# A change to a kernel

A Trainium2 kernel in raw Bass. Each change is traced through the code before it is run; then its result is given, and at the end why.

## The inputs

From the reference program:

~~~python
D_MODEL = 1024
BATCH = 1
SEQ = 512
DEPTH = 2
DEC_BATCH = 8
DEC_SEQ = 1
PAST_LEN = 2048
PAGE_SIZE = 128
N_A_LAYERS = DEPTH // 2
N_B_LAYERS = DEPTH - N_A_LAYERS
D_FF = 2816
HG_HEADS = 8
HG_DK = D_MODEL // HG_HEADS
HG_DV = D_MODEL // HG_HEADS
HG_CHUNK = 64
MLA_HEADS = 8
QK_NOPE = 128
QK_ROPE = 64
V_HEAD = 128
KV_RANK = 256
Q_RANK = 384
ROPE_THETA = 10000.0
Q_BLOCK = 128
EPS = 1e-6
SM_SCALE = (QK_NOPE + QK_ROPE) ** -0.5
kernel_name = 'hgrn2_mla_yoco_macaron_step'
_drawn_inputs = setup_inputs
def setup_inputs(seed: int = 0) -> dict:
    key = jax.random.key(seed)
    ks = iter(jax.random.split(key, 40))
    D = D_MODEL
    n_pages = PAST_LEN // PAGE_SIZE
    n_pool = (DEC_BATCH * n_pages * 5) // 4
    def nrm(shape, scale):
        return scale * jax.random.normal(next(ks), shape, jnp.float32)
    def gain(shape):
        return 1.0 + nrm(shape, 0.02)
    page_table = jax.random.permutation(next(ks), n_pool)[: DEC_BATCH * n_pages]
    page_table = page_table.reshape(DEC_BATCH, n_pages).astype(jnp.int32)
    return {
        'x_prompt': nrm((BATCH, SEQ, D), 1.0),
        'x_sample': nrm((DEC_BATCH, DEC_SEQ, D), 1.0),
        'c_prompt': nrm((BATCH, D), 1.0),
        'c_sample': nrm((DEC_BATCH, D), 1.0),
        'state_hgrn': nrm((N_A_LAYERS, DEC_BATCH, HG_HEADS, HG_DK, HG_DV), 0.5),
        'cache_ckv': nrm((n_pool, PAGE_SIZE, KV_RANK), 1.0),
        'cache_krope': nrm((n_pool, PAGE_SIZE, QK_ROPE), 1.0),
        'page_table': page_table,
        'w_ada': nrm((DEPTH, D, 9 * D), 0.5 * D ** -0.5),
        'b_ada': nrm((DEPTH, 9 * D), 0.02),
        'g_norm': gain((DEPTH, 3, D)),
        'w_ffn_gu': nrm((DEPTH, 2, D, 2 * D_FF), D ** -0.5),
        'w_ffn_down': nrm((DEPTH, 2, D_FF, D), D_FF ** -0.5),
        'hg_w_in': nrm((N_A_LAYERS, D, 4 * D), D ** -0.5),
        'hg_lb': nrm((N_A_LAYERS + 1, D), 0.5),
        'hg_g_out': gain((N_A_LAYERS, D)),
        'hg_w_out': nrm((N_A_LAYERS, D, D), D ** -0.5),
        'kv_w_ada': nrm((D, 2 * D), 0.5 * D ** -0.5),
        'kv_b_ada': nrm((2 * D,), 0.02),
        'kv_g_norm': gain((D,)),
        'kv_w_down': nrm((D, KV_RANK + QK_ROPE), D ** -0.5),
        'kv_g_latent': gain((KV_RANK,)),
        'kv_w_uk': nrm((KV_RANK, MLA_HEADS, QK_NOPE), KV_RANK ** -0.5),
        'kv_w_uv': nrm((KV_RANK, MLA_HEADS, V_HEAD), KV_RANK ** -0.5),
        'q_w_down': nrm((N_B_LAYERS, D, Q_RANK), D ** -0.5),
        'q_g_norm': gain((N_B_LAYERS, Q_RANK)),
        'q_w_up': nrm((N_B_LAYERS, Q_RANK, MLA_HEADS, QK_NOPE + QK_ROPE), Q_RANK ** -0.5),
        'attn_w_out': nrm((N_B_LAYERS, MLA_HEADS * V_HEAD, D), (MLA_HEADS * V_HEAD) ** -0.5),
        'g_final': gain((D,)),
    }
def setup_inputs(seed=0):
    import zlib
    import numpy as np
    out = dict(_drawn_inputs(seed))
    spreads = {}
    factors = {'cache_ckv': 5.157,
     'cache_krope': 8.0,
     'g_norm': 3.114,
     'hg_g_out': 8.0,
     'kv_g_norm': 8.438,
     'kv_g_latent': 8.012,
     'q_g_norm': 8.0,
     'g_final': 2.732,
     'kv_b_ada': 2.759}
    for name, (base, spread) in spreads.items():
        noise = np.random.default_rng([zlib.crc32(name.encode()), seed]).standard_normal(out[name].shape)
        drawn = base * np.exp(spread * noise) if base else spread * noise
        out[name] = __import__('jax').numpy.asarray(drawn.astype(out[name].dtype))
    for name, factor in factors.items():
        out[name] = (out[name] * factor).astype(out[name].dtype)
    return out
~~~

## The kernel

This version passes the check below. Parts that the changes do not touch are left out, as marked.

~~~python
from contextlib import ExitStack, contextmanager
import concourse.bass as bass
from concourse import mybir
F32 = mybir.dt.float32
F32R = mybir.dt.float32r
U32 = mybir.dt.uint32
I32 = mybir.dt.int32
ALU = mybir.AluOpType
ACT = mybir.ActivationFunctionType
AX_X = mybir.AxisListType.X
P = 128
D = 1024
# ... lines 13 to 24 left out
H = 8
# ... lines 26 to 45 left out
C_L0, C_KV, C_L1 = 0, 72, 88
NMOD = 160
V_NORM, V_FINAL, V_KVN, V_LAT, V_Q, V_HG, V_LB = 0, 48, 56, 64, 66, 69, 77
NVEC = 93
# ... lines 50 to 67 left out
class Tally:
    def __init__(self):
        self.n, self.per, self.i = {}, {}, None
    def add(self, key, by=1):
        self.n[key] = self.n.get(key, 0) + by
    def at(self, key, extra=0, times=1):
        v = self.n.get(key, 0) * times + extra
        if self.i is not None and self.per.get(key, 0):
            return self.i * (self.per[key] * times) + v
        return v
    def words(self, k):
        passes = range(self.count if self.i is not None else 1)
        assert len({STREAM[k + n * self.per.get("split", 0)] for n in passes}) == 1, k
        return STREAM[k]
    @contextmanager
    def loop(self, eng, count, per):
        before = dict(self.n)
        with eng.Fori(0, count) as i:
            self.i, self.per, self.count = i, per, count
            yield i
        self.i = None
        for k in list(self.n):
            step = self.n[k] - before.get(k, 0)
# ... lines 91 to 115 stand in the diff
            ("ada", 2, 0), ("ada", 3, 0), ("comb", 0, 0), ("finish", 3, 0)]
def build(nc, a, y_prompt, y_sample, st_prompt, st_sample, ckv_prompt, kr_prompt, ckv_sample, kr_sample):
    ctx = ExitStack()
    with ctx:
        at = [(nc.sbuf_base + 63) // 64 * 64]
        def place(name, shape, dt=F32, where=None):
            words = 1
# ... lines 123 to 150 left out
        vec = place("vec", [P, NVEC])
# ... lines 152 to 161 left out
        low = place("low", [P, 2, H])
# ... lines 163 to 173 left out
        sel = place("sel", [P, H])
# ... lines 175 to 182 left out
        ql = place("ql", [P, RK, NS, H])
        qrs = place("qrs", [ROPE, NS, H])
# ... lines 185 to 192 left out
        end = nc.sbuf_usable_end
# ... lines 194 to 205 left out
        (og, gg, qs, fg, kk, vv), e3 = group(
            ar, ("og", [P, H, NT], F32), ("gg", [P, H, NT], F32), ("qs", [P, 2, NT], F32), ("fg", [P, 2, NT], F32),
            ("kk", [P, 2, NT], F32), ("vv", [P, 2, NT], F32))
        (sgs, s1), e19 = group(scr, ("sgs", [P, 2, NT], F32), ("s1", [P, NT], F32))
        sgx, s2 = sgs[:, 0, :], sgs[:, 1, :]
# ... lines 211 to 213 left out
        (o_hi, o_lo), _ = group(ar, ("o_hi", [P, H, NT], F32R), ("o_lo", [P, H, NT], F32R))
# ... lines 215 to 230 left out
        (srow, pts, ctr, ol_hi, ol_lo, qpad), e11 = group(
            scr, ("srow", [P, 512], F32), ("pts", [P, 4, P], F32), ("ctr", [P, 4, 256], F32),
            ("ol_hi", [P, RK, NS, H], F32R), ("ol_lo", [P, RK, NS, H], F32R), ("qpad", [P, 2, 4, GW], F32))
# ... lines 234 to 236 left out
        (smx, snb, ssum, qdup, dup, snew), e16 = group(
            small, ("smx", [P, NS], F32), ("snb", [P, NS], F32), ("ssum", [P, NS], F32), ("qdup", [P, NS, H], F32),
            ("dup", [ROPE, P], F32), ("snew", [GW, NS], F32))
        (tm, tnew, dm, em, den, rden, wn, wnz, wts, selw), e17 = group(
            ar, ("tm", [NS, GW], F32), ("tnew", [NS, GW], F32), ("dm", [NS, CG + 1, GW], F32),
            ("em", [NS, CG + 1, GW], F32), ("den", [NS, CG, GW], F32), ("rden", [NS, GW], F32), ("wn", [NS, GW], F32),
            ("wnz", [NS, NS, H], F32), ("wts", [P, NS], F32), ("selw", [P, NS, H], F32))
# ... lines 244 to 249 left out
        assert max(e0, e1, e3, e7, e8, e10, e12, e18) <= end, (ar, end, e0, e1, e3, e7, e8, e10, e12, e18)
# ... lines 251 to 278 left out
        chain = sem("vector_step")
# ... lines 280 to 291 left out
        head_sq = sem("head_squared")
        head_root = sem("head_root_taken")
        head_root_s = sem("head_sample_root_taken")
        head_hi = sem("head_normed")
# ... lines 296 to 401 left out
        def _(sp):
# ... lines 403 to 423 left out
            def ada(view, col, s):
                columns(view, col, D, ADA_K * s, ADA_K)
# ... lines 426 to 511 left out
        def _(pool):
# ... lines 513 to 522 left out
            pool.dma_start(vrow[V_Q:V_HG, :], rows_of(a["q_g_norm"][0])).then_inc(s_in, 16)
            pool.dma_start(vrow[V_HG:V_LB, :], rows_of(a["hg_g_out"][0])).then_inc(s_in, 16)
# ... lines 525 to 534 left out
            def head_out(h, q):
                pool.wait_ge(st_done, T.at("head", 1))
                pool.nop(nofuse=True)
                pool.dma_start(st_p_v[bass.ds(h, 1)].rearrange("a k v -> (a k) v"), st[:, 3, :]).then_inc(st_out, 16)
                pool.wait_ge(ss_done, T.at("head", 3, 2))
# ... lines 540 to 542 left out
                pool.wait_ge(st_out, T.at("head", 16, 16))
                pool.sem_inc(st_free, 1)
                pool.wait_ge(ss_out[q], T.at(f"head{q}", 16, 16))
                pool.wait_ge(outs_read, T.at("head", 1))
# ... lines 547 to 578 left out
            pool.wait_ge(o_read, H)
            for b in range(1, NS):
                pages(b)
            pool.wait_ge(st_out, 16 * H)
# ... lines 583 to 587 left out
        def _(pe):
# ... lines 589 to 612 left out
            def ada(slab):
                k0 = T.n.get("slot", 0)
                turns = LAND * (k0 // RAW + 1)
                if T.i is not None:
                    turns = T.i * (LAND * T.per["slot"] // RAW) + turns
                pe.wait_ge(landed[k0 % RAW], turns)
                if slab == 0 and (T.n.get("ada", 0) or T.i is not None):
                    pe.wait_ge(rows_copied, T.at("ada"))
                w = raw[k0 % RAW][:].rearrange("p (k n) -> p k n", k=ADA_K)
                for kk in range(ADA_K):
                    k = ADA_K * slab + kk
                    for g in range(CG):
                        mm = pe.matmul(ps[g * GW:(g + 1) * GW, 6, 0:ADA_W], scz[:, k, :],
                                       w[:, kk, g * ADA_W:(g + 1) * ADA_W], start=(k == 0), stop=(k == KD - 1),
                                       tile_position=(0, g * GW))
                mm.then_inc(slot_used, 1)
                T.add("slot")
                if slab == ADA_S - 1:
                    T.add("ada")
            def ada_comb():
                pe.wait_ge(rows_copied, T.at("ada"))
                if T.n.get("comb", 0) or T.i is not None:
                    pe.wait_ge(mods_added, T.at("comb"))
# ... lines 636 to 731 left out
            def ffn(l, j, xh, xl, hid, stats=True, beside=None):
                due = False
                for half, mn in ((0, MFA), (1, MFB)):
# ... lines 735 to 748 left out
                    for m in range(by_hand):
                        hidden(xh, xl, half == 0 and not rounds and m == 0, due and m == 0, not rounds and m == 0, stats)
                        due = due and m > 0
                    if left > by_hand:
                        with T.loop(pe, (left - by_hand) // 4, {"slot": 4, "lo": 4, "up": 4}):
# ... lines 754 to 768 left out
            def out_tile(c, k, k0):
# ... lines 770 to 775 left out
                mm = tile(c % 2, HIDDEN, hi[:, k - k0, col:col + P], lo[:, k - k0, col:col + P], o_hi[:, k, :], o_lo[:, k, :],
# ... lines 777 to 781 left out
            def second_out():
# ... lines 783 to 785 left out
                pe.wait_ge(head_hi, H)
# ... lines 787 to 792 left out
            def hgrn_step(events, q, first):
# ... lines 794 to 799 left out
                for kind, j, n in events:
# ... lines 801 to 833 left out
                    elif kind == "first_out":
                        for idx in range(j, j + n):
                            c, k = divmod(idx, 4)
                            if idx == 0:
                                pe.wait_ge(i_read, T.at("proj"))
                                pe.wait_ge(head_hi, 4)
# ... lines 840 to 844 left out
                    elif kind == "ada":
                        ada(j)
                    elif kind == "comb":
                        ada_comb()
                    elif kind == "stat":
                        pe.wait_ge(head_sq, T.at("ns", 1))
                        out, done = att()
                        pe.matmul(out, ones[:], s1[:, 0:NP], start=True, stop=True).then_inc(done, 1)
                        T.add("ns")
                    elif kind == "stats":
                        out, done = att()
                        pe.matmul(out[:, 0:NS], ones[:], s1[:, NP:NT], start=True, stop=True).then_inc(done, 1)
                    elif kind == "vt":
                        out, done = att()
                        pe.wait_ge(v_ready, T.at("head", 1))
                        pe.wait_ge(fk_done, T.at("head", 1))
                        pe.wait_ge(q_ready, T.at("head", 1))
# ... lines 862 to 864 left out
                    elif kind == "level":
                        if j:
                            pe.wait_ge(level_ready, T.at("level", j))
# ... lines 868 to 872 left out
                    elif kind == "outer":
# ... lines 874 to 878 left out
                    elif kind == "kt":
                        pe.wait_ge(level_ready, T.at("level", 8))
                        T.add("level", 8)
# ... lines 882 to 885 left out
                    elif kind == "state":
# ... lines 887 to 892 left out
                    elif kind == "out":
                        out, done = att()
                        for c in range(4):
                            s = slice(c * P, (c + 1) * P)
                            if c == 1:
                                pe.wait_ge(st_done, T.at("head", 1))
# ... lines 899 to 902 left out
                    elif kind == "outs":
                        out, done = att()
                        pe.wait_ge(ss_done, T.at("head", 3, 2))
# ... lines 906 to 908 left out
                        if j:
                            mm = pe.matmul(out[:, NS:2 * NS], ones[:], s1[:, NP:NT], start=True, stop=True)
                        mm.then_inc(done, 1)
                    elif kind == "end":
                        T.add("head")
# ... lines 914 to 928 left out
            for s in range(ADA_S):
                ada(s)
# ... lines 931 to 933 left out
            pe.transpose(ps[:, 5, 256:256 + NMOD - C_L1], brow1[:], ident[0:NMOD - C_L1, 0:NMOD - C_L1]
                         ).then_inc(start_t, 1)
            ada_comb()
            for s in range(ADA_S):
                ada(s)
            ada_comb()
# ... lines 940 to 949 stand in the diff
            second_out()
            ffn(0, 1, hn_hi, hn_lo, hidden_a)
            hi, lo = slabs(KD, 256)
            split()
            pe.wait_ge(x_upd, T.at("res", 1))
            z_end, slot_end = fresh_pair(hi, lo, hn_hi, hn_lo, True, (x_upd, T.at("res", 2)))
# ... lines 956 to 1122 left out
            pe.wait_ge(o_read, H)
            pe.wait_ge(qd_ready, 1)
            pe.matmul(ps[:, 3, 0:NS * H], dup[:], qrs[:].rearrange("p b h -> p (b h)"), start=True, stop=True
                      ).then_inc(qd_made, 1)
            def new_scores():
                for b in range(NS):
                    o = ps[0:H, 7, b:b + 1]
# ... lines 1130 to 1204 left out
            for r in range(RK):
# ... lines 1206 to 1208 left out
                for b in range(NS):
                    mm = pe.matmul(ps[:, 6, r * 64 + b * H:r * 64 + (b + 1) * H], ol_all[:, b, rp], selw[:, b, :],
# ... lines 1211 to 1215 left out
            for h in range(H):
# ... lines 1217 to 1249 left out
        def _(act):
            T = Tally()
            def split_hi():
# ... lines 1253 to 1256 left out
                if n:
                    r = k % RAW
                    turns = LAND * (k // RAW + 1)
                    if T.i is not None:
                        turns = T.i * (LAND * T.per["split"] // RAW) + turns
# ... lines 1262 to 1264 left out
            def ada(slab):
                split_hi()
                if slab == ADA_S - 1:
                    act.wait_ge(slot_used, T.at("slot", 1))
                    if T.n.get("ada", 0) or T.i is not None:
                        act.wait_ge(comb_done, T.at("ada"))
                    act.activation(rows[:], ps[:, 6, 0:ADA_W], ACT.Copy).then_inc(rows_copied, 1)
                    T.add("ada")
                T.add("slot")
# ... lines 1274 to 1280 left out
            def take_root(n, out, dst):
                act.wait_ge(stats_done, T.at("sq"))
                act.activation(two(dst), pair[out], ACT.Sqrt, scale=1.0 / (n * P), bias=eps[:, 0:1]).then_inc(root_done, 1)
# ... lines 1284 to 1291 left out
            def x_root_of():
                act.wait_ge(x_stats, T.at("xn", 1, 2))
                act.activation(root8[:], ps[:, 5, NP - HT:HT], ACT.Sqrt, scale=1.0 / D, bias=eps[:, 0:1]).then_inc(x_root_s, 1)
                act.wait_ge(x_stats, T.at("xn", 2, 2))
                act.activation(two(root[:]), pair[2], ACT.Sqrt, scale=1.0 / D, bias=eps[:, 0:1]).then_inc(x_root, 1)
                T.add("xn")
            def scaled(c, xh):
                if c == 0:
                    act.wait_ge(amod_done, T.at("norm", 1))
                    T.add("norm")
                act.activation(xh[:, c, 0:NP], x[:, c, 0:NP], ACT.Copy, scale=amod[:, c, 0:1]).then_inc(aff_done, 1)
# ... lines 1303 to 1311 left out
            def ffn(l, j, xh=None, stats=True, beside=None):
                for half, mn in ((0, MFA), (1, MFB)):
                    rounds = ADA_ROUNDS[l, j][half]
                    for n in range(rounds):
                        for m in range(ADA_S):
                            hidden(stats and half == 0 and n == 0 and m == 0)
                            ada(m)
                            if beside is not None and half == 0 and n == 0:
                                beside(m)
                    for m in range(mn - ADA_S * rounds):
                        hidden(stats and half == 0 and rounds == 0 and m == 0)
                    for c in range(KD):
                        split_hi()
                        T.add("slot")
                        if half and c % 2:
                            for n in (c - 1, c):
                                x_square(n, updated(n))
                                if xh is not None:
                                    scaled(n, xh)
                                else:
                                    act.activation(yt[:, n, :], x[:, n, :], ACT.Copy, scale=vec[:, V_FINAL + n:V_FINAL + n + 1]
                                                   ).then_inc(y_done, 1)
                    T.add("res", KD)
            def out_projection(xh):
                for c in range(0, KD, 2):
                    split_hi()
                    T.add("slot")
                    for n in (c, c + 1):
                        x_square(n, updated(n))
                        scaled(n, xh)
                T.add("res", KD)
            def second_out(xh):
                for c in range(KD):
# ... lines 1345 to 1348 left out
                    scaled(c, xh)
                T.add("res", KD)
            def hgrn_step(events, q, h):
# ... lines 1352 to 1356 left out
                for kind, j, n in events:
                    if kind in ("tiles", "fresh"):
                        if j in (0, LATE) or n == 16:
                            split_hi()
                        for c in range(4):
# ... lines 1362 to 1368 left out
                            elif c == 1:
                                act.wait_ge(f_read, T.at("proj", 1))
                                act.activation(s2, s1[:], ACT.Sigmoid, scale=-1.0, bias=bcol[:, 2:3])
                                act.activation(s1[:], s1[:], ACT.Sigmoid, bias=bcol[:, 1:2]).then_inc(f_sig, 1)
# ... lines 1373 to 1379 left out
                    elif kind == "finish" and j == 3:
# ... lines 1381 to 1384 left out
                        act.activation(sgx.unsqueeze(1), gg[:, bass.ds(hn, 1), :], ACT.Sigmoid, bias=bcol[:, 4:5]
# ... lines 1386 to 1388 left out
                        if j in (0, 24):
                            split_hi()
                        if j in (14, 28):
                            T.add("slot")
                        if j == 28:
                            T.add("res", KD)
                    elif kind == "ada":
# ... lines 1396 to 1401 stand in the diff
                                act.wait_ge(att_read[b], T.at(f"att{b}", 1))
                        act.nop(nofuse=True)
                        act.activation(s1[:].unsqueeze(1), og[:, bass.ds(h if j == 2 else h - 1, 1), :], ACT.Square
                                       ).then_inc(head_sq, 1)
                        T.add("ns")
                    elif kind == "stat":
                        src, done, count, read = att()
                        act.wait_ge(done, count)
                        act.activation(s2[:, 0:NP], src, ACT.Sqrt, scale=1.0 / P, bias=eps[:, 0:1]).then_inc(read, 1)
# ... lines 1411 to 1413 left out
                    elif kind == "stats":
                        src, done, count, read = att()
                        act.wait_ge(done, count)
                        act.activation(s2[:, NP:NT], src[:, 0:NS], ACT.Sqrt, scale=1.0 / P, bias=eps[:, 0:1]).then_inc(read, 1)
# ... lines 1418 to 1420 left out
                    elif kind == "vt":
# ... lines 1422 to 1424 left out
                    elif kind == "kt":
# ... lines 1426 to 1428 left out
                    elif kind == "outer":
                        src, done, count, read = att()
                        act.wait_ge(done, count)
                        act.wait_ge(ss_done, T.at("head", j + 1, 2))
                        for b in range(4):
                            t = NP + 4 * j + b
                            mm = act.activation(kvo[:, b, :], src[:, b * P:(b + 1) * P], ACT.Copy, scale=kk[:, q, t:t + 1])
                        mm.then_inc(read, 1)
                    elif kind == "out":
                        src, done, count, read = att()
                        act.wait_ge(done, count)
                        act.activation(og[:, bass.ds(h, 1), 0:NP], src.unsqueeze(1), ACT.Copy).then_inc(read, 1)
                    elif kind == "outs":
                        src, done, count, read = att()
                        act.wait_ge(done, count)
                        if j:
                            act.activation(s2[:, NP:NT], src[:, NS:2 * NS], ACT.Sqrt, scale=1.0 / P, bias=eps[:, 0:1]
                                           ).then_inc(head_root_s, 1)
                        act.activation(og[:, bass.ds(h, 1), NP:NT], src[:, 0:NS].unsqueeze(1), ACT.Copy).then_inc(read, 1)
# ... lines 1448 to 1450 left out
                    elif kind == "end":
                        T.add("head")
                    elif kind in ("level", "state"):
# ... lines 1454 to 1467 left out
            act.activation(vec[:], ps[:, 5, 0:NVEC], ACT.Copy).then_inc(start_c, 1)
# ... lines 1469 to 1471 left out
            act.activation(low[:, 1, :], low[:, 0, :], ACT.Sigmoid, scale=-1.0).then_inc(low_done, 1)
            act.wait_ge(low_done, 1)
            act.activation(low[:, 0, :], low[:, 0, :], ACT.Sigmoid).then_inc(low_done, 1)
            for s in range(ADA_S):
                ada(s)
            act.wait_ge(x_placed, KD + 1)
            for c in range(KD):
                scaled(c, hn_hi)
            for s in range(ADA_S):
                ada(s)
            for c in range(KD):
# ... lines 1483 to 1493 stand in the diff
            def biased(n, dst):
                act.wait_ge(z_read, n + 1)
                act.activation(dst, dst, ACT.Identity, bias=bcol[:, n % 3:n % 3 + 1]).then_inc(z_ready, 1)
            split_hi()
            x_root_of()
            split_hi()
            for c in range(4):
                scaled(c, hnb_hi)
            biased(0, z[:, 0, :])
            biased(1, z[:, 1, :])
            for c in range(4, KD):
                scaled(c, hnb_hi)
# ... lines 1506 to 1548 left out
            for hp in range(4):
# ... lines 1550 to 1570 left out
                for u in range(10):
# ... lines 1572 to 1575 left out
                    if u < 8:
# ... lines 1577 to 1582 left out
                        act.activation(pp[:, w % 3, 0:n], src[:, 0:n], ACT.Exp, bias=nb[:, w:w + 1], scale=SM_SCALE,
# ... lines 1584 to 1596 left out
            def weights(b):
                act.wait_ge(smax_done, b + 1)
                act.activation(srow[:], ps[:, 3, :], ACT.Exp, bias=snb[:, b:b + 1], scale=SM_SCALE,
# ... lines 1600 to 1615 left out
            act.activation(em[:], dm[:], ACT.Exp, scale=SM_SCALE).then_inc(rescaled, 1)
# ... lines 1617 to 1619 left out
            def copy_y(w):
# ... lines 1621 to 1624 left out
                act.activation(ynat[:, t, c] if t < 4 else yns[:, c], ps[0:n, 4 + w % 4, :], ACT.Copy,
                               scale=rtok[0:n, t, 0:1]).then_inc(y_copied[0], 1)
            act.wait_ge(y_sums, 1)
            act.activation(rtok[:, 0:4, :], ps[:, 0, 0:8].rearrange("p (t a) -> p t a", a=2), ACT.Sqrt, scale=1.0 / D,
                           bias=eps[:, 0:1])
            act.activation(rtok[0:NS, 4, :], ps[0:NS, 0, 8:10], ACT.Sqrt, scale=1.0 / D, bias=eps[0:NS, 0:1]
# ... lines 1631 to 1635 left out
        def _(dve):
            T = Tally()
            def link(ins):
                ins.then_inc(chain, 1)
                T.add("chain")
                dve.wait_ge(chain, T.at("chain"))
# ... lines 1642 to 1656 left out
            def add_mods(col):
                dve.wait_ge(comb_done, T.at("comb", 1))
                for b in range(2):
                    cols = mods[:, bass.ds(col, 8), :].rearrange("p (g b) s -> p g b s", b=2)
                    added = bias[:, bass.ds(col, 8)].rearrange("p (g b) -> p g b", b=2)
                    ins = dve.tensor_tensor(cols[:, :, b, :],
                                            ps[:, 7, b * P:(b + 1) * P].rearrange("p (g s) -> p g s", g=CG)[:, :, 0:SEQS],
                                            added[:, :, b].unsqueeze(2).broadcast_to([P, CG, SEQS]), ALU.add)
                ins.then_inc(mods_added, 1)
                T.add("comb")
# ... lines 1667 to 1669 left out
            def split_act(src, hi, lo, done=None):
                link(dve.tensor_copy(hi, src))
                ins = dve.tensor_tensor(lo, src, hi, ALU.subtract)
                if done is not None:
                    ins.then_inc(done, 1)
# ... lines 1675 to 1682 left out
            def make_gate(base, factor):
                dve.wait_ge(mods_added, T.at("comb"))
# ... lines 1685 to 1688 left out
            def factors(base, gain):
                dve.wait_ge(mods_added, T.at("comb"))
# ... lines 1691 to 1694 left out
                dve.wait_ge(amod_done, T.at("norm"))
            def shifts(base, xh, xl):
                dve.wait_ge(mods_added, T.at("comb"))
# ... lines 1698 to 1703 left out
            def scaled(c, xh, xl):
# ... lines 1705 to 1713 left out
            def norm(xh, xl):
                T.add("xn")
                dve.wait_ge(x_root_s, T.at("xn"))
                link(dve.reciprocal(rs8[:], root8[:]))
                samples(xh, xl)
                dve.wait_ge(x_root, T.at("xn"))
                dve.reciprocal(rstd[:, 0:NP], root[:, 0:NP])
                link(dve.memset(rstd[:, NP:NT], 1.0))
            def column(n, m):
                return dve.tensor_copy(bcol[:, n:n + 1], ps[:, 2 * m + 1, HT:HT + 1])
            def hidden(m, hid, col=None, fresh=None):
# ... lines 1725 to 1727 left out
                if fresh is not None:
                    norm(*fresh)
# ... lines 1730 to 1742 left out
                split_act(hf[:], hi, lo, hid_done)
                T.add("up")
                T.add("slot")
            def residual(c, m, done=None):
# ... lines 1747 to 1753 left out
                xc = x[:, bass.ds(c, 1), :]
                g0 = gate[:, bass.ds(c * SEQS, 1)]
                link(dve.tensor_tensor(t9[:, m, 0:NS], pair[m][:, 1, HT - NS:HT], gate[:, bass.ds(c * SEQS + 1, NS)],
                                       ALU.mult))
                for lo, hi, t in ((0, HT, 0), (HT, NP, 1)):
                    dve.scalar_tensor_tensor(xc[:, :, lo:hi], pair[m][:, t, 0:hi - lo].unsqueeze(1), g0,
                                             xc[:, :, lo:hi], ALU.mult, ALU.add)
                dve.tensor_tensor(xc[:, :, NP:NT], xc[:, :, NP:NT], t9[:, m, 0:NS].unsqueeze(1), ALU.add
                                  ).then_inc(x_upd, 1)
            def prepared(c, xh, xl):
                add_square(c)
                if xh is not None:
                    scaled(c, xh, xl)
            def down(squares, xh=None, xl=None):
# ... lines 1768 to 1779 left out
                if squares and xh is not None:
                    scaled(KD - 1, xh, xl)
# ... lines 1782 to 1815 left out
            def second_out(*following):
# ... lines 1817 to 1826 left out
                scaled(KD - 1, xh, xl)
            def out_projection(gate_base, *following):
# ... lines 1829 to 1840 left out
                scaled(KD - 1, xh, xl)
            def hgrn_step(events, q, h, hnext, ada_col=None):
# ... lines 1843 to 1847 left out
                for kind, j, n in events:
                    if kind in ("tiles", "fresh"):
# ... lines 1850 to 1853 left out
                        for c in range(4):
                            if not j < 8 * (c + 1) <= j + n:
                                continue
                            if c == 0:
                                if kind == "fresh":
                                    norm(hn_hi, hn_lo)
# ... lines 1860 to 1862 left out
                            elif c == 1:
# ... lines 1864 to 1866 left out
                                dve.tensor_tensor(two(s1[:]), pair[1], two(rstd[:]), ALU.mult).then_inc(f_read, 1)
# ... lines 1868 to 1872 left out
                            else:
                                dve.wait_ge(slot_used, T.at("slot", 1))
                                column(4, 1)
                                dve.tensor_tensor(gg[:, bass.ds(hnext, 1), :].rearrange("p a (h n) -> p (a h) n", h=2),
                                                  pair[1], two(rstd[:]), ALU.mult).then_inc(g_read, 1)
                                T.add("slot")
                    elif kind == "finish":
# ... lines 1880 to 1883 left out
                        elif j == 1:
                            dve.wait_ge(f_sig, T.at("proj", 1))
                            lb, ub = low[:, 0, bass.ds(hnext, 1)], low[:, 1, bass.ds(hnext, 1)]
                            dve.tensor_scalar(fg[:, 1 - q, :], s1[:], ub, lb, ALU.mult, ALU.add)
                            dve.tensor_scalar(kk[:, 1 - q, :], s2, ub, None, ALU.mult).then_inc(fk_done, 1)
                        else:
                            dve.wait_ge(act_part, T.at("proj", 2, 2))
                            g = gg[:, bass.ds(hnext, 1), :]
                            dve.scalar_tensor_tensor(g, g, bcol[:, 4:5], sgx.unsqueeze(1), ALU.add, ALU.mult
                                                     ).then_inc(g_ready, 1)
                            T.add("proj")
                    elif kind == "first_out":
                        if j == 0:
                            make_gate(C_L0 + 40, 1.0)
# ... lines 1898 to 1901 left out
                        for c in range(KD):
                            if j <= 4 * c + 3 < j + n:
                                out_chunk(c)
                    elif kind == "ada":
                        ada_slot()
                    elif kind in ("stat", "stats"):
                        att()
# ... lines 1909 to 1925 stand in the diff
                        src, done, count, read = att()
                        dve.wait_ge(done, count)
                        qh, kh, fh = qs[:, q, 0:NP], kk[:, q, 0:NP], fg[:, q, 0:NP]
                        if j == 0:
                            dve.tensor_tensor(qh, qh, fh, ALU.mult).then_inc(level_ready, 1)
                            dve.tensor_tensor(attn[:].rearrange("p (c t) -> p c t", c=4),
                                              src.rearrange("p (c t) -> p c t", c=4),
                                              ident.unsqueeze(1).broadcast_to([P, 4, P]), ALU.mult).then_inc(read, 1)
# ... lines 1934 to 1949 left out
                        dve.copy_predicated(later(attn[:], j).rearrange("p (c b) m -> p c b m", c=4),
                                            picked.unsqueeze(1).broadcast_to([P, 4, P // (2 * m), m]),
                                            later(src, j).rearrange("p (c b) m -> p c b m", c=4)).then_inc(read, 1)
                    elif kind == "state":
                        src, done, count, read = att()
                        dve.wait_ge(done, count)
                        dve.wait_ge(st_free, T.at("head", 1))
# ... lines 1957 to 1963 left out
                        dve.wait_ge(st_done, T.at("head", 1))
                        dve.sem_inc(read, 1)
                    elif kind == "outer":
# ... lines 1967 to 1969 left out
                        if j == 0:
                            dve.wait_ge(ss_in[q], T.at(f"head{q}", 16, 16))
# ... lines 1972 to 1976 left out
                    elif kind in ("vt", "kt", "out", "outs"):
                        att()
                    elif kind == "end":
                        T.add("head")
                        T.add(f"head{q}")
            def small_norm(chunks, n, gain, hi, lo):
# ... lines 1983 to 1985 left out
                for c in range(n):
                    link(dve.scalar_tensor_tensor(chunks[:, c, :], chunks[:, c, :], vec[:, gain + c:gain + c + 1],
                                                  tn[:, 1, :], ALU.mult, ALU.mult))
                    split_act(chunks[:, c, :], hi[:, c, :], lo[:, c, :])
# ... lines 1990 to 1999 left out
            dve.tensor_reduce(sel[:], ident.rearrange("p (g h) -> p h g", g=CG)[:, 0:H, :], AX_X, ALU.add)
# ... lines 2001 to 2006 left out
            dve.tensor_tensor(low[:, 0, :], vec[:, V_LB:V_LB + H], vec[:, V_LB + H:V_LB + 2 * H], ALU.subtract
# ... lines 2008 to 2011 left out
            add_mods(C_L0 + 8)
            factors(C_L0, V_NORM)
            for c in range(KD):
                scaled(c, hn_hi, hn_lo)
            for _ in range(ADA_S):
                ada_slot()
            add_mods(C_L0)
            shifts(C_L0, hn_hi, hn_lo)
            for c in range(KD - 1):
                add_square(c)
            ffn(0, 0, C_L0 + 16, hidden_a, (hn_hi, hn_lo), (C_L0 + 24, V_NORM + 8, hn_hi, hn_lo), C_L0 + 8 * ADA_FIRST)
            dve.wait_ge(s_pt, 16 * SUB)
            dve.wait_ge(lane_done, 1)
            link(dve.tensor_scalar(lane[:], lane[:], SUB - 1, None, ALU.bitwise_and))
            link(dve.tensor_scalar(pt_sb[:], pt_sb[:], float(SUB), None, ALU.mult))
# ... lines 2027 to 2038 stand in the diff
            def latent(n, dst, m):
                if m == 0 and n in (0, 3):
                    dve.wait_ge(z_done, 1 + 2 * (n // 3))
                else:
                    dve.wait_ge(slot_used, T.at("slot", 1))
                    T.add("slot")
# ... lines 2045 to 2049 left out
            norm(hn_hi, hn_lo)
            modulation(C_L1, V_NORM + 24, hnb_hi, hnb_lo)
            split_lo()
            for c in range(2):
                scaled(c, hnb_hi, hnb_lo)
            latent(0, z[:, 0, :], 0)
            for c in range(2, 4):
                scaled(c, hnb_hi, hnb_lo)
            latent(1, z[:, 1, :], 1)
            for c in range(4, KD):
                scaled(c, hnb_hi, hnb_lo)
# ... lines 2061 to 2063 left out
            def latents(m):
                if m == 0:
                    dve.wait_ge(st_out, 16 * H)
                    for j in range(2):
                        dve.wait_ge(ss_out[j], 16 * H // 2)
# ... lines 2069 to 2082 left out
            norm(hnb_hi, hnb_lo)
# ... lines 2084 to 2092 left out
            for c in range(QK):
                dve.scalar_tensor_tensor(qz[:, c, :], qz[:, c, :], vec[:, V_Q + c:V_Q + c + 1], tn[:, 1, :],
# ... lines 2095 to 2107 left out
            link(dve.tensor_copy(dup[:].rearrange("p (a n) -> p a n", a=2),
                                 ident[0:ROPE, 0:ROPE].unsqueeze(1).broadcast_to([ROPE, 2, ROPE])))
# ... lines 2110 to 2169 left out
            link(dve.tensor_copy(qdup[:].rearrange("p b h -> p (b h)"), ps[:, 3, 0:NS * H]))
            def sequence_queries(b):
# ... lines 2172 to 2174 left out
                dve.tensor_copy(qpad[:, q, 0:RK, 0:H], ql[:, :, b, :])
                for e in range(2):
                    rp = slice(e * ROPE, (e + 1) * ROPE)
                    ins = dve.tensor_copy(qpad[rp, q, RK + e, 0:H], qdup[rp, b, :])
# ... lines 2179 to 2196 left out
            for b in range(NS):
                maxima(b)
                if b == 0:
                    dve.wait_ge(new_mul, 1)
                    dve.tensor_copy(snew[0:H, :], ps[0:H, 7, 0:NS]).then_inc(sel_ready, 1)
# ... lines 2202 to 2209 left out
            fan = lambda v: v.unsqueeze(1).broadcast_to([NS, CG, GW])
# ... lines 2211 to 2222 left out
            link(dve.tensor_tensor(wnz[:], ident[0:NS, 0:NS].unsqueeze(2).broadcast_to([NS, NS, H]),
                                   wn[:, 0:H].unsqueeze(1).broadcast_to([NS, NS, H]), ALU.mult))
            dve.wait_ge(wts_t, 1)
            link(dve.tensor_copy(wts[:], ps[:, 2, 0:NS]))
            dve.tensor_tensor(selw[:], sel[:].unsqueeze(1).broadcast_to([P, NS, H]),
                              wts[:].unsqueeze(2).broadcast_to([P, NS, H]), ALU.mult).then_inc(selw_done, 1)
            dve.wait_ge(olt_done, 1)
            combined = ps[:, 6, 0:RK * NS * H]
            split_act(combined, ol_hi[:].rearrange("p r b h -> p (r b h)"), ol_lo[:].rearrange("p r b h -> p (r b h)"), olsplit)
# ... lines 2232 to 2253 left out
_OUTS = [(1, NP, D), (NS, 1, D), (1, 1, H, P, P), (1, NS, H, P, P), (1, NP, KV), (1, NP, ROPE), (NS, 1, KV),
# ... lines 2255 to 2279 left out
def kernel(**inputs):
# ... lines 2281 to 2291 left out
    outs = [nc.dram_tensor(f"out_{i}", s, _mybir.dt.float32, kind="ExternalOutput").ap() for i, s in enumerate(_OUTS)]
# ... lines 2293 to 2295 left out
~~~

## The check

Each version is built for the chip and then run in the instruction-level simulator with its race detector on. The run must end, and the outputs must be finite and agree with the reference within bounds. A version can fail by a data race, a semaphore race, a deadlock, NaN or inf, wrong values, a read of memory that it has not written, or a refusal by the build. The simulator fills memory that was never written with NaN and refuses most reads of bytes that still belong to an earlier tile.

## Change 1, to the kernel above

~~~diff
--- before.py
+++ after.py
@@ -91,25 +91,29 @@
             assert step == per.get(k, 0), (k, step, per.get(k, 0))
             self.n[k] = before.get(k, 0) + count * step
         self.per = {}
-def hgrn_events(slab, normed=True):
+def hgrn_events(slab, normed=True, scaled=True):
     t = lambda a, n: [("tiles", a, n)]
     g = lambda kind, j=0: [(kind, j, 0)]
     ada = lambda j: g("ada", slab + j)
     norm = lambda kind: g(kind) if normed else []
+    scale = lambda kind: g(kind, 2) if scaled else []
     comb = g("comb") if slab == ADA_S - 2 else []
-    return (g("vt") + t(0, 3) + g("level", 0) + t(3, 3) + g("level", 1) + t(6, 3) + g("level", 2) + g("finish", 0)
+    return (g("vt") + t(0, 3) + g("level", 0) + scale("scale") + t(3, 3) + g("level", 1) + scale("gain") + t(6, 3)
+            + g("level", 2) + scale("halves") + g("finish", 0)
             + t(9, 3) + g("level", 3) + t(12, 2) + g("outer", 0) + t(14, 2) + ada(0) + g("level", 4) + g("finish", 1)
-            + norm("square") + t(16, 2) + g("level", 5) + t(18, 2) + g("outer", 1) + t(20, 2) + g("level", 6) + t(22, 2)
-            + norm("stat") + g("level", 7) + t(24, 2) + g("outs", normed) + g("kt") + t(26, 2) + g("state")
-            + t(28, 2) + norm("invert") + g("out") + t(30, 2) + ada(1) + comb + g("finish", 3) + norm("apply") + g("end"))
+            + norm("square") + t(16, 2) + g("level", 5) + t(18, 2) + g("outer", 1) + t(20, 2) + g("level", 6) + norm("stat") + t(22, 2)
+            + g("level", 7) + t(24, 2) + g("outs", normed) + g("kt") + t(26, 2) + g("state")
+            + t(28, 2) + norm("invert") + g("out") + t(30, 2) + ada(1) + comb + g("finish", 3) + g("end"))
 def last_events():
     t = lambda a, n: [("first_out", a, n)]
     g = lambda kind, j=0: [(kind, j, 0)]
-    return (g("vt") + t(0, 2) + g("level", 0) + t(2, 2) + g("level", 1) + t(4, 2) + g("level", 2) + t(6, 2)
+    norm = lambda j: g("scale", j) + g("gain", j) + g("halves", j)
+    return (g("vt") + t(0, 2) + g("level", 0) + g("scale", 2) + t(2, 2) + g("level", 1) + g("gain", 2) + t(4, 2) + g("level", 2)
+            + g("halves", 2) + t(6, 2)
             + g("level", 3) + t(8, 2) + g("outer", 0) + t(10, 2) + g("level", 4) + g("square", 1) + t(12, 2) + g("level", 5)
-            + t(14, 2) + g("ada", 2) + g("outer", 1) + t(16, 2) + g("level", 6) + t(18, 2) + g("stat") + g("level", 7)
-            + g("outs", True) + t(20, 2) + g("kt") + t(22, 2) + g("state") + g("invert") + g("out") + g("apply")
-            + t(24, 2) + g("end") + g("square", 2) + t(26, 2) + g("stat") + g("stats") + g("invert") + g("apply", 2) + t(28, 4)
+            + t(14, 2) + g("ada", 2) + g("outer", 1) + t(16, 2) + g("level", 6) + g("stat") + t(18, 2) + g("level", 7)
+            + g("outs", True) + t(20, 2) + g("kt") + t(22, 2) + g("state") + g("invert") + g("out") + norm(1)
+            + t(24, 2) + g("end") + g("square", 2) + t(26, 2) + g("stat") + g("stats") + g("invert") + norm(0) + t(28, 4)
             + g("ada", 3) + g("comb"))
 def project_events():
     return [("fresh", 0, 16), ("finish", 0, 0), ("ada", 0, 0), ("ada", 1, 0), ("finish", 1, 0), ("tiles", 16, 16),
@@ -940,10 +944,12 @@
             pe.wait_ge(x_placed, KD + 1)
             ffn(0, 0, hn_hi, hn_lo, hidden_a)
             hgrn_step(project_events(), 1, True)
-            hgrn_step(hgrn_events(0, False), 0, False)
+            hgrn_step(hgrn_events(0, False, False), 0, False)
+            hgrn_step(hgrn_events(2, True, False), 1, False)
+            hgrn_step(hgrn_events(0), 0, False)
             per = {"slot": 8, "lo": 4, "ada": 1, "comb": 1, "proj": 2, "att": 32, "att0": 16, "att1": 16, "level": 16,
                    "head": 2, "ns": 2}
-            with T.loop(pe, 3, per):
+            with T.loop(pe, 2, per):
                 for q in (1, 0):
                     hgrn_step(hgrn_events(2 * q), q, False)
             hgrn_step(last_events(), 1, False)
@@ -1396,6 +1402,8 @@
                         ada(j)
                     elif kind == "square":
                         act.wait_ge(fk_done, T.at("proj", 0 if j else 1))
+                        if j == 1:
+                            act.wait_ge(head_hi, H - 2)
                         if j == 2:
                             act.wait_ge(head_hi, H - 1)
                             for b in range(2):
@@ -1483,11 +1491,13 @@
                 x_square(c)
             ffn(0, 0, hn_hi)
             hgrn_step(project_events(), 1, None)
-            hgrn_step(hgrn_events(0, False), 0, 0)
+            hgrn_step(hgrn_events(0, False, False), 0, 0)
+            hgrn_step(hgrn_events(2, True, False), 1, 1)
+            hgrn_step(hgrn_events(0), 0, 2)
             per = {"slot": 8, "split": 8, "ada": 1, "proj": 2, "att": 32, "att0": 16, "att1": 16, "head": 2, "ns": 2}
-            with T.loop(act, 3, per) as i:
+            with T.loop(act, 2, per) as i:
                 for q in (1, 0):
-                    hgrn_step(hgrn_events(2 * q), q, i * 2 + (2 - q))
+                    hgrn_step(hgrn_events(2 * q), q, i * 2 + (4 - q))
             hgrn_step(last_events(), 1, 7)
             second_out(hn_hi)
             ffn(0, 1, hn_hi)
@@ -1909,17 +1919,18 @@
                     elif kind == "invert":
                         dve.wait_ge(head_root, T.at("ns", 1))
                         dve.reciprocal(s2[:, 0:NP], s2[:, 0:NP])
-                    elif kind == "apply":
-                        n = h if j == 2 else h - 1
+                    elif kind == "scale":
                         dve.wait_ge(head_root_s, T.at("ns", 1))
                         link(dve.reciprocal(s2[:, NP:NT], s2[:, NP:NT]))
-                        head = bass.ds(n, 1)
-                        link(dve.tensor_tensor(s1[:].unsqueeze(1), og[:, head, :], s2.unsqueeze(1), ALU.mult))
-                        link(dve.scalar_tensor_tensor(s1[:].unsqueeze(1), s1[:].unsqueeze(1), vec[:, bass.ds(n + V_HG, 1)],
-                                                      gg[:, head, :], ALU.mult, ALU.mult))
+                        link(dve.tensor_tensor(s1[:].unsqueeze(1), og[:, bass.ds(h - j, 1), :], s2.unsqueeze(1), ALU.mult))
+                        T.add("ns")
+                    elif kind == "gain":
+                        link(dve.scalar_tensor_tensor(s1[:].unsqueeze(1), s1[:].unsqueeze(1),
+                                                      vec[:, bass.ds(h - j + V_HG, 1)], gg[:, bass.ds(h - j, 1), :],
+                                                      ALU.mult, ALU.mult))
+                    elif kind == "halves":
                         dve.nop(nofuse=True)
-                        split_act(s1[:].unsqueeze(1), o_hi[:, head, :], o_lo[:, head, :], head_hi)
-                        T.add("ns")
+                        split_act(s1[:].unsqueeze(1), o_hi[:, bass.ds(h - j, 1), :], o_lo[:, bass.ds(h - j, 1), :], head_hi)
                     elif kind == "comb":
                         add_mods(ada_col)
                     elif kind == "level":
@@ -2027,12 +2038,14 @@
             dve.tensor_tensor(idx[:], pt_sb[:], lane[:].broadcast_to([P, NS]), ALU.add).then_inc(idx_ready, 1)
             dve.wait_ge(s_tab, 16)
             hgrn_step(project_events(), 1, None, 0, C_L0 + 56)
-            hgrn_step(hgrn_events(0, False), 0, 0, 1)
+            hgrn_step(hgrn_events(0, False, False), 0, 0, 1)
+            hgrn_step(hgrn_events(2, True, False), 1, 1, 2, C_L0 + 64)
+            hgrn_step(hgrn_events(0), 0, 2, 3)
             per = {"slot": 8, "split": 8, "hi": 4, "comb": 1, "proj": 2, "att": 32, "att0": 16, "att1": 16, "head": 2,
                    "head0": 1, "head1": 1, "ns": 2, "chain": 30}
-            with T.loop(dve, 3, per) as i:
+            with T.loop(dve, 2, per) as i:
                 for q in (1, 0):
-                    hgrn_step(hgrn_events(2 * q), q, i * 2 + (2 - q), i * 2 + (3 - q), i * 8 + (C_L0 + 64))
+                    hgrn_step(hgrn_events(2 * q), q, i * 2 + (4 - q), i * 2 + (5 - q), i * 8 + (C_L0 + 72))
             hgrn_step(last_events(), 1, 7, None, C_L1)
             second_out(C_L0 + 48, V_NORM + 16, hn_hi, hn_lo)
             ffn(0, 1, C_L0 + 64, hidden_a, (hn_hi, hn_lo), (C_KV, V_KVN, hn_hi, hn_lo), C_L1 + 8)
~~~

### Trace

1. The diff, hunk by hunk.
 - `hgrn_events` gains `scaled=True`. "apply" goes from the end of the step. "scale", "gain" and "halves" with j=2 stand after levels 0, 1 and 2. "stat" moves ahead of `t(22, 2)`.
 - `last_events` holds the triple three times, with j = 2, 1, 0, and "stat" moves ahead of `t(18, 2)`.
 - PE, ACT and DVE peel two more steps, and their loops go from 3 passes to 2, with new `h`, `hnext` and `ada_col` offsets.
 - ACT "square" with j == 1 also waits `head_hi` for `H - 2`.
 - DVE "apply" is split into three kinds. It touches s1, s2, og, gg, o_hi, o_lo, `head_root_s`, `head_hi`, `chain` and the tally `ns`.

2. Head indices. Step 0 is not normed, and step 1 (peeled) squares head 0 but scales nothing. Step 2 (peeled) scales h-2 = 0. In the loop, i=0 gives q=1 h=3 and q=0 h=4; i=1 gives h=5 and h=6. These scale heads 1, 2, 3 and 4. The last step has h=7 and its triples take heads 5, 6 and 7. All eight heads are normed once, in order. `hnext` is `i*2 + (5-q)`: 4, 5, 6, 7. That is correct.

3. Ada columns. Of the `hgrn_events` lists, only the slab-2 one holds "comb", so it is for q=1. Old passes used C_L0+64, +72 and +80. Now the peeled step 1 uses +64, and the loop uses `i*8 + (C_L0+72)`: +72 and +80. Step 2 has slab 0 and no "comb" if ADA_S is 4, so its missing `ada_col` is unused. The old code agrees, since its `per` has one comb per pair.

4. Do tallies still match `per`? Each apply had four links: reciprocal, multiply, gain, and the copy in `split_act`. Scale has two, gain one and halves one. So the pair keeps `"chain": 30`. `ns` is added once per step on DVE, in scale, which gives 2. ACT adds it in square and PE in stat, once each. Peeling one whole pair moves the start of each tally by one `per`, so slot parity, `k % RAW` and `turns` carry on unchanged. The assertion in `loop` holds.

5. Does moving `T.add("ns")` into scale break "invert"? In step 1 `ns`=0 and invert waits `head_root` for 1. In step 2 scale waits `head_root_s` for 1 and sets `ns`=1; invert then waits for 2. In step 6 scale sets 5 and invert waits 6. In the last step scale(2) waits 6 and sets 6, invert waits 7, scale(1) waits 7 and sets 7, the second invert waits 8, and scale(0) waits 8. ACT raises `head_root_s` in "outs" of steps 1 to 7, seven times; the "stats" event has to give the eighth, and its tail is left out but unchanged. The old apply waited on the same eight values.

6. Is s2 live across the step boundary without being overwritten? After invert of step h, the values last until scale in step h+1. Between them stand "out" (ACT writes og), `t(30,2)` (DVE writes gg), ada, comb, and finish 3, which writes `sgx`, the other half of `sgs`. Then vt and level 0 follow. No printed line there writes s2. The next write is ACT's `act.activation(s2, s1[:], ...)` at `t(14,2)`, after `act.wait_ge(f_read, ...)`. DVE raises `f_read` after scale's linked multiply. That closes s2.

7. Is s1 live from square until halves? It first holds the squares: PE reads 0:NP in stat and NP:NT in outs. Scale overwrites s1. It comes after invert's `head_root` wait and its own `head_root_s` wait, and each root follows the matmul that read s1. From scale to halves `t(3,3)` and `t(6,3)` intervene. The first crosses no boundary, since 3 to 6 holds no multiple of 8. The second crosses 8, so chunk 0 (q) is evacuated between gain and halves.

8. Could chunk 0 write s1? Its DVE and ACT lines are left out. The printed part shows s1 as the target only for c == 1, and `qs[:, 1-q]` exists for q. `act_part` is counted twice per projection, with `sgx` as the printed temporary of the g half. If ACT's q temporary were s2 it would still follow scale, as long as it waits for DVE's q evacuation. Only s1 would be harmful, and nothing printed says so. This stays a small residue.

9. Then DVE writes s1 for f at `t(14,2)`. The last read of s1 is the subtract in halves, earlier on DVE, and between them the `link` in level 3 makes DVE wait for an instruction that comes after that subtract. ACT's next square waits `fk_done`, attached to an instruction after that subtract on DVE. The Trainium skill's VectorE page warns about a same-engine read after write; scale→gain and gain→halves both cross a `link`, whose wait precedes the consumer. The copy to o_hi is linked too before the subtract reads it.

10. The last step has no finish 1, so `fk_done` with `T.at("proj", 0)` says nothing about halves(2). The new `act.wait_ge(head_hi, H - 2)` asks for 6. By then heads 0 to 5 have given exactly 6, the sixth from halves(2). Halves(2) stands after level 2 on DVE, and needs nothing that ACT does after square(1). Square(2) asks for 7, met by halves(1) just after "out". Stat's write of s2 follows square on ACT, so it is also behind scale's read.

11. The overlays. `group(ar, og, gg, ...)` and `group(ar, o_hi, o_lo)` start at the same address, with equal [P,H,NT] 4-byte shapes. So o_hi[n] lies on og[n], and o_lo[n] on gg[n]. Head h-2 of og was squared one step earlier. Scale's read is linked and gain's read of gg is linked before halves writes. ACT's og writes go to head h and DVE's gg writes to h+1, which are other rows. Scale indexes og by `h - j`, so an un-overwritten row is read.

12. PE in the last step: `first_out` waits `head_hi` for 4 and reads o_hi and o_lo for k 0 to 3. Under the delay, heads 0 to 4 were due by the end of step 6, so the count can be met without the last step. `second_out` waits for H, met by halves(0). No deadlock there.

13. "stat" moved past `t(22,2)`. Tiles take no att bank, so the att sequence stays vt, l0..l3, outer 0, l4, l5, outer 1, l6, stat, l7, and so on, on all three engines alike. Could PE hang at stat? It needs square, which needs `fk_done` from finish 1, and that needs `f_sig` after tiles 14. All of these are earlier. The bank's former user is outer 1, which ACT reads before its own stat. ACT's stat needs only PE's stat, and the DVE event is a bare `att()`. No cycle. The same holds before `t(18,2)` in the last step.

14. Operands. The expressions `h - j` and `h - j + V_HG` are of the form used before. The nop ahead of the dynamic halves is kept. In step 1 `scaled` is False, so no negative head is formed. PE and ACT have printed no handler for "scale", "gain" or "halves", just as there was none for "apply" and "invert" there.

15. Weighing. Counts, indices and liveness agree. The riskiest new access is s1 held from scale to halves and s2 held over the step edge. They are closed by `f_read` and `fk_done` in ordinary steps and by `act.wait_ge(head_hi, H - 2)` in the last. The residue is the unseen chunk 0 code. The forecast is a pass.

Verdict before the run: it passes the check (chance of passing: 85 in 100).

### Result

The version passed the check. It also gave the right result on a Trainium2 chip.

## Why change 1 passed

A near version failed with a data race:

~~~text
RaceCondition: Single-core race (core 0)
WRITE(s1_118) without proper synchronization with prior op READ(s1_118) which is DVE instruction #822, but this WRITE is only synchronized with DVE instructions through #820.
Prior Instruction I-19659 : DVE TensorTensor wait:S[vector_step]>=183 out=[dt.float32r@o_lo_124_set+2600:[[4160, 128], [1, 520]]] in=[dt.float32@s1_118_set:[[520, 128], [1, 520]], dt.float32r@o_hi_123_set+2600:[[4160, 128], [1, 520]]] op=AluOpType.subtract  update:S[head_normed]++1
[cut]
~~~

From that version to this one:

~~~diff
--- before.py
+++ after.py
@@ -1403,4 +1403,6 @@
                     elif kind == "square":
                         act.wait_ge(fk_done, T.at("proj", 0 if j else 1))
+                        if j == 1:
+                            act.wait_ge(head_hi, H - 2)
                         if j == 2:
                             act.wait_ge(head_hi, H - 1)
~~~

The place most easily broken is `s1` in the last step. "halves" with j=2 ends in `split_act(s1[:]..., head_hi)`, whose subtract reads `s1`. ACT's "square" with j=1 then overwrites `s1`. In ordinary steps `fk_done` orders the two: "finish" 1 on DVE follows halves, and square waits for it. `last_events` has no "finish", and there the wait is `T.at("proj", 0 if j else 1)`, a count met by the step before.

The added `act.wait_ge(head_hi, H - 2)` closes this. Heads 0 to 4 give five increments before the last step, and halves(2) for head 5 gives the sixth, attached to that very subtract.

The near version lacks only those two lines. Its message names DVE #822, a subtract reading `s1_118` and `o_hi_123_set+2600`, updating `head_normed`, with the write ordered only through #820. Offset 2600 is 5 × 520, which is head 5, so the read is halves(2) of the last step. The message does not print the writer; likely it is the Square of that step. The rule, that a write needs an ordering with the last read on another engine, comes from the message and from the skill's statement that engines run in parallel unless a semaphore joins them.

The trace in hindsight. The forecast was right. Step 10 decided it: the wait for 6 is met only by halves(2).

Step 7 is right that `t(3,3)` crosses no boundary and that `t(6,3)` crosses 8, between gain and halves. Step 12's "heads 0 to 4 were due by the end of step 6" recounts correctly.

Step 4 is false in "Peeling one whole pair moves the start of each tally by one `per`": the peeled step 1 has `scaled` False, so on DVE `ns` moves by 1 and not 2, and `chain` by four less than 30. This is harmless, because `loop` compares only the step of one pass with `per`, and the waits start from the tally as it stands. 

Steps 5 (the "stats" root), 7 and 8 (chunk 0 on ACT and DVE) rested on left-out lines. The pass settles, for the simulator, that chunk 0 does not spoil `s1` or `s2`, and that the eighth root arrives.

To carry over. When a read of a shared scratch buffer is deferred into the next step, check each variant of that step, above all a final one without the producer events, for a wait that counts the last deferred read before another engine rewrites the buffer.
